# Transformer stack of six residual blocks, with several attention kinds, 512 tokens

A Trainium2 kernel in Tile, and a series of changes to it. Each change is traced through the code, then its result is given.

The residual stream stays in SBUF as eight tiles `self.h` of 128 features by 512 tokens, and `run` passes it through `mixer`, `xattn`, `mlp`, `ffn1`, `mix2`, `ffn2` and `final`. Most weights are loaded by DMA in `wsub` and split into a high and a low `F32R` part, so that `lin` and `nat` build each product from three matmuls accumulated in a PSUM tile. ScalarE does the exponentials, logarithms and high-part copies, while VectorE does the elementwise arithmetic, maxima and scans. Every tile belongs to a tag of a pool with a fixed number of slots, and `T` and `R` take theirs from the per-phase pool `tmp`. Tile derives the semaphores from the reads and writes, so what the author must get right is which rows and columns are used and how long each tile holds its slot.

## The inputs

The reference program's inputs, by name, type and shape:

~~~text
x: float32 [1, 512, 1024]
mem: float32 [1, 256, 1024]
norm_mix_g: float32 [1024]
w_in: float32 [1024, 3096]
fox_b_f: float32 [8]
fox_q_norm_g: float32 [64]
fox_k_norm_g: float32 [64]
gla_w_gate2: float32 [16, 256]
gla_b_gate: float32 [256]
gla_out_norm_g: float32 [512]
w_out: float32 [1024, 1024]
norm_xattn_g: float32 [1024]
norm_mem_g: float32 [1024]
xattn_wq: float32 [1024, 1024]
xattn_wkv: float32 [1024, 2048]
xattn_q_norm_g: float32 [256]
xattn_k_norm_g: float32 [256]
xattn_wo: float32 [1024, 1024]
norm_mlp_g: float32 [1024]
mlp_w1: float32 [1024, 4096]
mlp_w2: float32 [4096, 1024]
ffn1_norm_2: float32 [1, 1024]
ffn1_w1_2: float32 [1, 1024, 2816]
ffn1_w3_2: float32 [1, 1024, 2816]
ffn1_w2_2: float32 [1, 2816, 1024]
mix_norm_2: float32 [1, 1024]
w_in_2: float32 [1, 1024, 6960]
da_lambda_2: float32 [1, 4, 64]
da_head_norm_2: float32 [1, 8, 128]
cmp_pos_2: float32 [1, 2, 32, 64]
cmp_w1_2: float32 [1, 2, 2048, 256]
cmp_w2_2: float32 [1, 2, 256, 64]
w_proj_da_2: float32 [1, 1024, 1024]
w_proj_nsa_2: float32 [1, 1024, 1024]
w_out_2: float32 [1, 1024, 1024]
ffn2_norm_2: float32 [1, 1024]
ffn2_w1_2: float32 [1, 1024, 2816]
ffn2_w3_2: float32 [1, 1024, 2816]
ffn2_w2_2: float32 [1, 2816, 1024]
final_norm_2: float32 [1024]
~~~

## The kernel

This version passes the check below. Parts that the changes do not touch are left out, as marked.

~~~python
from contextlib import ExitStack
import numpy as np
import concourse.bass as bass
import concourse.bacc as bacc
import concourse.tile as tile
from concourse import mybir
from concourse.bass_utils import run_bass_kernel_spmd
F32 = mybir.dt.float32
F32R = mybir.dt.float32r
BF16 = mybir.dt.bfloat16
I32 = mybir.dt.int32
AF = mybir.ActivationFunctionType
OP = mybir.AluOpType
AX = mybir.AxisListType
S = 512
D = 1024
ML = 256
EPS = 1e-6
FF2 = 2816
NEG = -1e30
GCOLS = {}
_c = 0
# ... lines 23 to 27 left out
NGC = _c
class Net:
    def __init__(self, tc, a, dbg=None):
        self.tc, self.nc, self.a = tc, tc.nc, a
        self.dbg = dbg or (lambda *x: None)
    def ps(self, name="lin"):
        return self.psum[name].tile([128, 512], F32, name=name)
    def mm(self, out, lhsT, rhs, start, stop, **kw):
        self.nc.tensor.matmul(out, lhsT, rhs, start=start, stop=stop, **kw)
    def tt(self, out, in0, in1, op):
        self.nc.vector.tensor_tensor(out, in0, in1, op=op)
    def stt(self, out, in0, scalar, in1, op0, op1):
        self.nc.vector.scalar_tensor_tensor(out, in0, scalar, in1, op0=op0, op1=op1)
    def act(self, out, in_, func, **kw):
        self.nc.scalar.activation(out, in_, func, **kw)
    def lo(self, out, full, hi):
        self.tt(out, full, hi.bitcast(F32), OP.subtract)
    def split(self, src, pool, tag, n=512, hring=False, lring=False):
        hi = self.R(n) if hring else pool.tile([128, n], F32R, name=tag + "h")
        lo = self.R(n) if lring else pool.tile([128, n], F32R, name=tag + "l")
        self.act(hi, src, AF.Copy)
        self.lo(lo, src, hi)
        return hi, lo
    def T(self, tag, p=128, n=512):
        return self.tmp.tile([128, 512], F32, name="t" + tag)[:p, :n]
    def R(self, n=512):
        return self.tmp.tile([128, 512], F32R, name="r", bufs=3)[:, :n]
    def gcol(self, name, i=0):
        return self.gc[:, GCOLS[name][0] + i:GCOLS[name][0] + i + 1]
    def wsub(self, ap):
        _, kt, n = ap.shape
        raw = self.wraw.tile([128, 1024], F32, name="wraw")
        r = raw[:, :kt * n].rearrange("p (k n) -> p k n", k=kt)
        self.nc.sync.dma_start(r, ap)
        t = self.wspl.tile([128, 2, 1024], F32R, name="wspl")
        h = t[:, 0, :kt * n]
        l = t[:, 1, :kt * n]
        self.act(h, raw[:, :kt * n], AF.Copy)
        self.lo(l, raw[:, :kt * n], h)
        return h.rearrange("p (k n) -> p k n", k=kt), l.rearrange("p (k n) -> p k n", k=kt)
    def lin(self, w, X, n=S, m=128, k0=0):
        kt = w.shape[1]
        ps = self.ps()
        i = 0
        for c in range(0, kt, 8):
            ke = min(kt, c + 8)
            h, l = self.wsub(w[:, c:ke, :])
            for k in range(ke - c):
                xh, xl = X[c + k]
                self.mm(ps[:m, :n], h[:, k, :], xh, i == 0, False)
                self.mm(ps[:m, :n], h[:, k, :], xl, False, False)
                i += 1
                self.mm(ps[:m, :n], l[:, k, :], xh, False, i == kt)
        return ps
    def nat(self, w, X, ntok, evac):
        W = [self.wsub(w[0]), self.wsub(w[1])]
        for i in range(ntok):
            ps = self.ps()
            sl = slice(i * 128, (i + 1) * 128)
            for k in range(8):
                h, l = W[k // 4]
                xh, xl = X[k]
                self.mm(ps[:, :256], xh[:, sl], h[:, k % 4, :], k == 0, False)
                self.mm(ps[:, :256], xl[:, sl], h[:, k % 4, :], False, False)
                self.mm(ps[:, :256], xh[:, sl], l[:, k % 4, :], False, k == 7)
            evac(i, ps[:, :256])
    def rstd_from(self, ps, n, d, pool, name):
        t = self.T("c", 128, n)
        r = pool.tile([128, n], F32, name=name) if pool else self.T("d", 128, n)
        self.act(t, ps, AF.Ln, scale=1.0 / d, bias=self.eps)
        self.act(r, t, AF.Exp, scale=-0.5)
        return r
    def norm(self, h, g, n=S, natural=False, pool=None, spool=None):
        pool = pool or self.xp
        spool = spool or self.stat
        X = []
        acc = self.T("a", 128, n)
        for k in range(8):
            hi = pool.tile([128, n], F32R, name=f"x{k}h")
            lo = pool.tile([128, n], F32R, name=f"x{k}l")
            self.act(hi, h[k], AF.Copy, scale=self.gcol(g, k))
            self.stt(lo, h[k], self.gcol(g, k), hi.bitcast(F32), OP.mult, OP.subtract)
            X.append((hi, lo))
            sq = acc if k == 0 else self.T("b", 128, n)
            self.act(sq, h[k], AF.Square)
            if k:
                self.tt(acc, acc, sq, OP.add)
        ps = self.ps()
        self.mm(ps[:, :n], self.ones, acc, True, True)
        rb = self.rstd_from(ps[:, :n], n, D, spool, "rstdb")
        if not natural:
            return X, rb
        ps = self.ps()
        m = n // 128
        for i in range(m):
            self.mm(ps[:, i:i + 1], acc[:, i * 128:(i + 1) * 128], self.ones[:, 0:1], True, True)
        rn = self.rstd_from(ps[:, :m], m, D, spool, "rstdn")
        return X, rb, rn
    def residual(self, ps, j, scale=None):
        if scale is None:
            self.tt(self.h[j], ps, self.h[j], OP.add)
        else:
            self.stt(self.h[j], ps, scale, self.h[j], OP.mult, OP.add)
    def softmax(self, ps, n, dst, factor=None, scale=True):
        nm = self.small.tile([128, 1], F32, name="nm")
        self.nc.vector.tensor_reduce(nm, ps, axis=AX.X, op=OP.max, negate=True)
        rs = self.small.tile([128, 1], F32, name="rs")
        self.act(dst, ps, AF.Exp, bias=nm, accum_out=rs)
        ri = self.small.tile([128, 1], F32, name="ri")
        self.nc.vector.reciprocal(ri, rs)
        if factor is not None:
            self.tt(ri, ri, factor, OP.mult)
        if scale:
            self.nc.vector.tensor_scalar(dst, dst, ri, None, op0=OP.mult)
        return ri
    def causal(self, ps, qb):
        n = (qb + 1) * 128
        self.mm(ps[:, qb * 128:n], self.identb, self.maskb, False, True)
    @staticmethod
    def po(qb):
        return 128 * (qb * (qb + 1) // 2)
    def pt(self, P, kb):
        n = (4 - kb) * 128
        ps = self.ps("tr")
        for qb in range(kb, 4):
            self.nc.tensor.transpose(ps[:, (qb - kb) * 128:(qb - kb + 1) * 128],
                                     P[:, self.po(qb) + kb * 128:self.po(qb) + (kb + 1) * 128], self.ident)
        hi = self.ptp.tile([128, 512], F32R, name="pth")
        lo = self.ptp.tile([128, 512], F32R, name="ptl")
        self.act(hi[:, :n], ps[:, :n], AF.Copy)
        self.lo(lo[:, :n], ps[:, :n], hi[:, :n])
        return hi[:, :n], lo[:, :n]
    def move(self, dst, src):
        self.nc.sync.dma_start(dst.bitcast(F32), src.bitcast(F32))
    def stacks(self, hi, lo, pool):
        U = pool.tile([128, 2, 512], F32R, name="qu")
        d = self.move
        d(U[0:64, 0], hi[0:64])
        d(U[64:128, 0], lo[0:64])
        d(U[0:64, 1], lo[64:128])
        d(U[64:128, 1], hi[64:128])
        return U
    def dup(self, t, pool, name):
        U = pool.tile([128, 2, 512], F32R, name=name)
        d = self.move
        for j in range(2):
            for r in range(2):
                d(U[r * 64:(r + 1) * 64, j], t[j * 64:(j + 1) * 64])
        return U
    def fold(self, ps, dst):
        t = self.T("b", 64, 512)
        self.act(t, ps[64:128], AF.Copy)
        self.tt(dst, ps[0:64], t, OP.add)
    def head_norm(self, ps, rb, gain, pool, tag, **kw):
        q = self.T("a", 128, 512)
        self.tt(q, ps, rb, OP.mult)
        sq = self.T("b", 128, 512)
        self.act(sq, q, AF.Square)
        p2 = self.ps()
        self.mm(p2, self.bones, sq, True, True)
        r = self.rstd_from(p2, 512, 64, None, None)
        self.stt(q, q, gain, r, OP.mult, OP.mult)
        return self.split(q, pool, tag, **kw)
    def rope(self, src, dst):
        sw = self.T("b", 128, 512)
        for q in range(4):
            self.nc.sync.dma_start(sw[q * 32:(q + 1) * 32], src[(q ^ 1) * 32:(q ^ 1) * 32 + 32])
        self.tt(sw, sw, self.sint, OP.mult)
        self.tt(dst, src, self.cost, OP.mult)
        self.tt(dst, dst, sw, OP.add)
    def nat_parts(self, ps, scale, hi, lo):
        self.act(hi, ps, AF.Copy, scale=scale)
        self.stt(lo, ps, scale, hi.bitcast(F32), OP.mult, OP.subtract)
    def run(self):
        tc, nc, a = self.tc, self.nc, self.a
        with ExitStack() as ctx:
            def pool(name, bufs, c=ctx):
                return c.enter_context(tc.tile_pool(name=name, bufs=bufs))
            def psum(name, bufs):
                return ctx.enter_context(tc.tile_pool(name="ps" + name, bufs=bufs, space=bass.MemoryType.PSUM))
# ... lines 208 to 212 left out
            self.wspl = pool("wspl", 3)
            self.small = pool("small", 8)
            self.stat = pool("stat", 1)
            self.psum = {"lin": psum("lin", 3), "s": psum("s", 2), "tr": psum("tr", 2), "o": psum("o", 1)}
            self.setup()
            for f in (self.mixer, self.xattn, self.mlp, self.ffn1, self.mix2, self.ffn2):
                with ExitStack() as c2:
                    self.ph = c2
                    self.tmp = pool("tmp", 2, c2)
                    f()
                self.stage(f.__name__)
            with ExitStack() as c2:
                self.tmp = pool("tmp", 2, c2)
                self.final()
    def stage(self, name):
        for k in range(8):
            self.dbg(f"h_{name}", self.h[k], k)
    def setup(self):
        nc, a = self.nc, self.a
        self.h = []
        for k in range(8):
            t = self.hp.tile([128, S], F32, name=f"h{k}")
            nc.sync.dma_start(t, a["xT"][k])
            self.h.append(t)
        self.gc = self.const.tile([128, NGC], F32, name="gc")
        nc.sync.dma_start(self.gc, a["gcols"])
        self.ident = self.const.tile([128, 128], F32, name="ident")
        nc.sync.dma_start(self.ident, a["ident"])
        self.identb = self.const.tile([128, 128], BF16, name="identb")
        nc.vector.tensor_copy(self.identb, self.ident)
        self.bones = self.const.tile([128, 128], F32, name="bones")
        nc.sync.dma_start(self.bones, a["bones"])
        self.maskb = self.const.tile([128, 128], BF16, name="maskb")
        m = self.wraw.tile([128, 1024], F32, name="wraw")
        nc.sync.dma_start(m[:, :128], a["maskneg"])
        nc.vector.tensor_copy(self.maskb, m[:, :128])
        self.ones = self.const.tile([128, 128], F32, name="ones")
        nc.vector.memset(self.ones, 1.0)
        self.eps = self.const.tile([128, 1], F32, name="eps")
        nc.vector.memset(self.eps, EPS)
        self.gx = self.const.tile([128, 3], F32, name="gx")
# ... lines 254 to 256 left out
        self.dah = self.const.tile([128, 8], F32, name="dah")
        c = GCOLS["dah"][0]
        nc.vector.tensor_scalar(self.dah, self.gc[:, c:c + 8], 1.0 - LAM0, None, op0=OP.mult)
    def mixer(self):
        nc, a, tmp = self.nc, self.a, self.tmp
        X, rb, rn = self.norm(self.h, "mix", natural=True)
        y = self.newpool("y", 1, self.ph)
        self.ptp = self.newpool("ptp", 2, self.ph)
        Y = [None] * 8
        ps = self.lin(a["t_misc"][0], X, m=64)
        with ExitStack() as c:
            p1 = self.newpool("fox1", 1, c)
            p2 = self.newpool("fox2", 2, c)
            self.misc = p1.tile([64, 512], F32, name="misc")
            self.tt(self.misc, ps[:64], rb[:64], OP.mult)
            self.fox(X, rb, rn, Y, y, p1, p2)
            self.gla_in(X, rb, y)
        with ExitStack() as c:
            p1 = self.newpool("gla1", 1, c)
            self.gla(X, rb, rn, Y, p1, p1, self.newpool("gla2", 2, c))
            for j in range(8):
                self.residual(self.lin(a["t_wout"][j], Y), j)
    def log_sigmoid(self, src, bias, n, rows):
        tmp = self.tmp
        e = self.T("a", 128, 512)
        m = self.T("b", 128, 512)
        e, m = e[rows, :n], m[rows, :n]
        self.act(e, src, AF.Abs, bias=bias)
        self.act(e, e, AF.Exp, scale=-1.0)
        self.act(e, e, AF.Ln, bias=1.0)
        self.nc.vector.tensor_scalar(m, src, bias, 0.0, op0=OP.add, op1=OP.min)
        self.tt(m, m, e, OP.subtract)
        return m
    def fox(self, X, rb, rn, Y, y, p1, p2):
        nc, a, tmp = self.nc, self.a, self.tmp
        r8 = slice(0, 8)
        ls = self.log_sigmoid(self.misc[0:8], self.gcol("bf")[0:8], 512, r8)
        c = self.T("c", 128, 512)
        on = self.T("d", 8, 512)
        nc.vector.memset(on, 1.0)
        nc.vector.tensor_tensor_scan(c[r8], on, ls, 0.0, op0=OP.mult, op1=OP.add)
        cm = p1.tile([128, 512], F32R, name="cm")
        nc.vector.memset(cm.bitcast(F32), 0.0)
        for r in (0, 64):
            self.act(cm[r:r + 8], c[r8], AF.Copy)
            self.lo(cm[r + 32:r + 40], c[r8], cm[0:8])
        sel = p1.tile([128, 8, 128], F32R, name="sel")
        raw = self.wraw.tile([128, 1024], F32, name="wraw")
        nc.sync.dma_start(raw, a["foxsel"])
        self.act(sel, raw.rearrange("p (h n) -> p h n", h=8), AF.Copy)
        V = p1.tile([128, 4, 8, 2, 64], F32R, name="foxv")
        for g in range(2):
            def evac(i, ps, g=g):
                p = ps.rearrange("p (h d) -> p h d", h=4)
                self.nat_parts(p, rn[:, i:i + 1], V[:, i, 4 * g:4 * g + 4, 0, :], V[:, i, 4 * g:4 * g + 4, 1, :])
            self.nat(a["n_fv"][g], X, 4, evac)
        for t in range(4):
            kh, kl = self.head_norm(self.lin(a["t_fox"][4 + t], X), rb, self.gcol("foxk"), p2, "k", hring=True)
            KD = self.dup(kh, p2, "kd")
            qh, ql = self.head_norm(self.lin(a["t_fox"][t], X), rb, self.gx[:, 0:1], p2, "q", lring=True)
            U = self.stacks(qh, ql, p2)
            yt = self.T("d")
            for j in range(2):
                h = 2 * t + j
                r = slice(64 * j, 64 * j + 64)
                P = p2.tile([128, 1280], F32, name="P")
                for qb in range(4):
                    n = (qb + 1) * 128
                    q = slice(qb * 128, n)
                    ps = self.ps("s")
                    self.mm(ps[:, :n], U[:, j, q], KD[:, j, :n], True, False)
                    self.mm(ps[:, :n], qh[r, q], kl[r, :n], False, False)
                    self.mm(ps[:, :n], sel[r, h, :], cm[r, :n], False, False)
                    self.causal(ps, qb)
                    self.softmax(ps[:, :n], n, P[:, self.po(qb):self.po(qb) + n])
                o = self.ps("o")
                for kb in range(4):
                    th, tl = self.pt(P, kb)
                    self.mm(o[:, kb * 128:], V[:, kb, h], th, kb == 0, False)
                    self.mm(o[:, kb * 128:], V[:, kb, h], tl, False, kb == 3)
                self.fold(o, yt[r])
            self.dbg("fox", yt, t)
            Y[t] = self.split(yt, y, f"y{t}")
    def gla_in(self, X, rb, y):
        nc, a, tmp = self.nc, self.a, self.tmp
        g2 = tmp.tile([64, 256], F32, name="g2")
        nc.sync.dma_start(g2[32:64], a["gate2"])
        rs = self.T("d", 128, 512)
        nc.sync.dma_start(rs, a["reset"])
        self.cs = []
        for i in range(2):
            ps = self.ps()
            self.mm(ps, g2[32:64, i * 128:(i + 1) * 128], self.misc[32:64], True, True)
            ls = self.log_sigmoid(ps, self.gcol("bgate", i), 512, slice(0, 128))
            c = y.tile([128, 512], F32, name=f"cs{i}")
            nc.vector.tensor_tensor_scan(c, rs, ls, 0.0, op0=OP.mult, op1=OP.add)
            self.cs.append(c)
    def gla(self, X, rb, rn, Y, y, p1, p2):
        nc, a, tmp = self.nc, self.a, self.tmp
        V = p1.tile([128, 4, 512], F32, name="glav")
        for g in range(2):
            def evac(i, ps, g=g):
                self.act(V[:, i, g * 256:(g + 1) * 256], ps, AF.Copy, scale=rn[:, i:i + 1])
            self.nat(a["n_gv"][g], X, 4, evac)
        mk = p1.tile([128, 4, 128], I32, name="glamask")
        nc.sync.dma_start(mk, a["glamask"])
        qd, kd, kn, dc = [], [], [], []
        for i in range(2):
            cs = self.cs[i]
            c3 = cs.rearrange("p (n c) -> p n c", c=64)
            q = p1.tile([128, 512], F32, name=f"gq{i}")
# ... lines 368 to 378 left out
            k2 = p1.tile([128, 512], F32, name=f"gk{i}")
            self.tt(k2, k, e, OP.mult)
            kd.append(k2)
            dd = p1.tile([128, 8], F32, name=f"gdc{i}")
# ... lines 383 to 391 left out
            kk = p1.tile([128, 4, 128], F32, name=f"gkn{i}")
# ... lines 393 to 395 left out
        for h in range(4):
            g = p1.tile([128, 512], F32, name=f"gr{h}")
            self.tt(g, self.lin(a["t_gr"][h], X), rb, OP.mult)
            silu.append(g)
        for i in range(2):
            sp = p1.tile([128, 8, 128], F32, name=f"gsp{i}")
# ... lines 402 to 410 left out
            for j in range(2):
# ... lines 412 to 417 left out
                A = p2.tile([128, 4, 128], F32, name="gA")
# ... lines 419 to 428 left out
                og = p2.tile([128, 512], F32, name="go")
# ... lines 430 to 441 left out
    def xattn(self):
# ... lines 443 to 446 left out
        with ExitStack() as c:
            rp = self.newpool("memraw", 1, c)
            mem = []
            for k in range(8):
                t = rp.tile([128, ML], F32, name=f"mem{k}")
                nc.sync.dma_start(t, a["memT"][k])
                mem.append(t)
            M, mrb, mrn = self.norm(mem, "mem", n=ML, natural=True, pool=mp, spool=mp)
        p2 = self.newpool("xa2", 2, self.ph)
        X, rb = self.norm(self.h, "xat")
        Y = []
        def norm256(ws, X, rb, n, gains, tag, pool):
            qs, sqs = [], []
            for w in ws:
                ps = self.lin(w, X, n=n)
                q = self.T("ae"[len(qs)], 128, n)
                self.tt(q, ps[:, :n], rb, OP.mult)
                sq = self.T("bf"[len(qs)], 128, n)
                self.act(sq, q, AF.Square)
                qs.append(q)
                sqs.append(sq)
            p = self.ps()
            self.mm(p[:, :n], self.ones, sqs[0], True, False)
            self.mm(p[:, :n], self.ones, sqs[1], False, True)
            r = self.rstd_from(p[:, :n], n, 256, None, None)
            out = []
            for i, q in enumerate(qs):
                self.stt(q, q, gains[i], r, OP.mult, OP.mult)
                out.append(self.split(q, pool, f"x{tag}p{i}", n))
            return out
        for h in range(4):
            V = p2.tile([128, 2, 2, 256], F32R, name="xv", bufs=1)
            def evac(i, ps):
                self.nat_parts(ps, mrn[:, i:i + 1], V[:, i, 0], V[:, i, 1])
            self.nat(a["n_xv"][h], M, 2, evac)
            K = norm256([a["t_xk"][2 * h + i] for i in range(2)], M, mrb, ML,
                        [self.gcol("xk", i) for i in range(2)], "k", p2)
            Q = norm256([a["t_xq"][2 * h + i] for i in range(2)], X, rb, S,
                        [self.gx[:, 1 + i:2 + i] for i in range(2)], "q", p2)
            P = p2.tile([128, 4, 256], F32, name="xP")
            for qb in range(4):
                q = slice(qb * 128, qb * 128 + 128)
                ps = self.ps("s")
                for i in range(2):
# ... lines 491 to 495 left out
            for m in range(2):
# ... lines 497 to 499 left out
                hi = self.ptp.tile([128, 512], F32R, name="pth")
                lo = self.ptp.tile([128, 512], F32R, name="ptl")
# ... lines 502 to 514 left out
    def mlp(self):
# ... lines 516 to 518 left out
        for half in range(2):
            U = []
# ... lines 521 to 528 left out
    def swiglu(self, g, w1, w3, w2):
# ... lines 530 to 532 left out
        for half in range(2):
            U = []
# ... lines 535 to 546 left out
    def ffn1(self):
        self.swiglu("f1", "t_f1a", "t_f1b", "t_f1c")
    def ffn2(self):
        self.swiglu("f2", "t_f2a", "t_f2b", "t_f2c")
    def mix2(self):
        nc, a, tmp = self.nc, self.a, self.tmp
        X, rb, rn = self.norm(self.h, "mix2", natural=True)
        YD, YN = [], []
        with ExitStack() as c0:
            y = self.newpool("yd", 1, c0)
            z = self.newpool("yn", 1, c0)
            with ExitStack() as c1:
                self.ptp = self.newpool("ptp", 2, c1)
                rp = self.newpool("rope", 1, c1)
                self.cost = rp.tile([128, 512], F32, name="cost")
                nc.sync.dma_start(self.cost, a["cosT"])
                self.sint = rp.tile([128, 512], F32, name="sint")
                nc.sync.dma_start(self.sint, a["sinT"])
                with ExitStack() as c:
                    self.da(X, rb, rn, YD, y, self.newpool("da1", 1, c), self.newpool("da2", 2, c))
                with ExitStack() as c:
                    self.nsa(X, rb, rn, YN, z, self.newpool("ns1", 1, c), c)
            with ExitStack() as c:
                zp = self.newpool("zp", 1, c)
                G = [zp.tile([128, 512], F32, name=f"mg{j}") for j in range(8)]
                for i, (wg, wp, Y) in enumerate((("t_ga", "t_pda", YD), ("t_gb", "t_pns", YN))):
                    Y = [self.split(t, zp, f"z{k}") for k, t in enumerate(Y)]
                    for j, m in enumerate(G):
                        s = self.T("a")
                        self.tt(s, self.lin(a[wg][j], X), rb, OP.mult)
                        self.act(s, s, AF.Sigmoid)
                        ps = self.lin(a[wp][j], Y)
                        if i == 0:
                            self.tt(m, ps, s, OP.mult)
                        else:
                            self.tt(s, ps, s, OP.mult)
                            self.tt(m, m, s, OP.add)
                G = [self.split(m, self.xp, f"x{j}") for j, m in enumerate(G)]
                for j in range(8):
                    self.residual(self.lin(a["t_wo2"][j], G), j)
    def da(self, X, rb, rn, Y, y, p1, p2):
        nc, a, tmp = self.nc, self.a, self.tmp
        lam = p1.tile([128, 4, 64], F32, name="lam")
        nc.sync.dma_start(lam, a["dal"].partition_broadcast(128))
        pr = p1.tile([128, 2, 64], F32, name="lamp")
        l4 = lam.rearrange("p (a b) d -> p a b d", b=2)
        self.tt(pr, l4[:, :, 0], l4[:, :, 1], OP.mult)
        ls = p1.tile([128, 2], F32, name="lams")
        nc.vector.tensor_reduce(ls, pr, axis=AX.X, op=OP.add)
        self.act(ls, ls, AF.Exp)
        nl = p1.tile([128, 1], F32, name="nlam")
        self.tt(nl, ls[:, 1:2], ls[:, 0:1], OP.subtract)
        nc.vector.tensor_scalar(nl, nl, -LAM0, None, op0=OP.add)
        for pair in range(4):
            V = p1.tile([128, 4, 2, 256], F32R, name="dav")
            def evac(i, ps):
                self.nat_parts(ps, rn[:, i:i + 1], V[:, i, 0], V[:, i, 1])
            self.nat(a["n_vda"][pair], X, 4, evac)
            for hh in range(2):
# ... lines 606 to 611 left out
                KD = self.dup(kh, p2, "kd")
# ... lines 613 to 617 left out
                U = self.stacks(qh, ql, p2)
                A = p2.tile([128, 1280], F32, name="P")
                for qb in range(4):
# ... lines 621 to 623 left out
                    for j in range(2):
                        r = slice(64 * j, 64 * j + 64)
                        ps = self.ps("s")
                        self.mm(ps[:, :n], U[:, j, q], KD[:, j, :n], True, False)
                        self.mm(ps[:, :n], qh[r, q], kl[r, :n], False, False)
                        self.causal(ps, qb)
                        P = p2.tile([128, 512], F32, name=f"P{j}")
                        ri = self.softmax(ps[:, :n], n, P[:, :n], factor=nl if j else None, scale=bool(j))
                        Ps.append((P[:, :n], ri))
                    self.stt(A[:, self.po(qb):self.po(qb) + n], Ps[0][0], Ps[0][1], Ps[1][0], OP.mult, OP.add)
                o = self.ps("o")
                dv = slice(hh * 128, hh * 128 + 128)
                for kb in range(4):
                    th, tl = self.pt(A, kb)
                    self.mm(o[:, kb * 128:], V[:, kb, 0, dv], th, kb == 0, False)
                    self.mm(o[:, kb * 128:], V[:, kb, 0, dv], tl, False, False)
                    self.mm(o[:, kb * 128:], V[:, kb, 1, dv], th, False, kb == 3)
                sq = self.T("b", 128, 512)
                self.act(sq, o, AF.Square)
                yt = y.tile([128, 512], F32, name=f"y{h}")
                nc.vector.tensor_scalar(yt, o, self.dah[:, h:h + 1], None, op0=OP.mult)
                p = self.ps()
                self.mm(p, self.ones, sq, True, True)
                r = self.rstd_from(p, 512, 128, None, None)
                self.tt(yt, yt, r, OP.mult)
                self.dbg("da", yt, h)
                Y.append(yt)
    def nsa(self, X, rb, rn, Y, z, p1, ctx):
        nc, a, tmp = self.nc, self.a, self.tmp
        cmask = p1.tile([128, 4, 2, 32], BF16, name="cmask")
        raw = self.wraw.tile([128, 1024], F32, name="wraw")
        nc.sync.dma_start(raw[:, :256], a["cmask"])
        nc.vector.tensor_copy(cmask, raw[:, :256].rearrange("p (a b c) -> p a b c", a=4, b=2))
        cval = p1.tile([128, 4], F32, name="cval")
        nc.sync.dma_start(cval, a["cval"])
        ps = self.lin(a["t_gns"][0], X, m=48)
        gT = self.T("a", 48, 512)
        self.tt(gT, ps[:48], rb[:48], OP.mult)
        ps = self.ps("tr")
        for i in range(4):
            nc.tensor.transpose(ps[:, i * 48:(i + 1) * 48], gT[:, i * 128:(i + 1) * 128], self.ident[:48, :48])
        gate = p1.tile([128, 4, 16, 3], F32, name="gate")
        g2 = gate.rearrange("p a b c -> p (a b c)")
        nc.vector.tensor_scalar(g2, ps[:, :192], -80.0, None, op0=OP.max)
        self.act(g2, g2, AF.Exp, scale=-1.0)
        nc.vector.tensor_scalar(g2, g2, 1.0, None, op0=OP.add)
        nc.vector.reciprocal(g2, g2)
        gv = p1.tile([128, 4, 16], F32, name="gv")
        self.tt(gv, gate[:, :, :, 0], cval[:, :, None].to_broadcast([128, 4, 16]), OP.mult)
        V = p1.tile([128, 4, 2, 2, 2, 64], F32R, name="nsv")
        def evac(i, ps):
            p = ps.rearrange("p (b g d) -> p b g d", b=2, g=2)
            for b in range(2):
                self.nat_parts(p[:, b], rn[:, i:i + 1], V[:, i, b, :, 0, :], V[:, i, b, :, 1, :])
        self.nat(a["n_vsw"][0], X, 4, evac)
        KB = []
# ... lines 680 to 686 left out
        with ExitStack() as c:
            kcT, Vc = self.compress(X, rb, p1, self.newpool("cmp", 1, c))
        p2 = self.newpool("ns2", 2, ctx)
        for t in range(8):
            g = t // 4
            qc = p2.tile([128, 512], F32, name="qc", bufs=1)
            self.stt(qc, self.lin(a["t_qn"][t], X), 0.125, rb, OP.mult, OP.mult)
            q1 = self.T("c", 128, 512)
            self.rope(qc, q1)
            qh, ql = self.split(q1, None, "q", hring=True, lring=True)
            U = self.stacks(qh, ql, p2)
            ps = self.ps("s")
            for qb in range(4):
                q = slice(qb * 128, qb * 128 + 128)
                self.mm(ps[:, qb * 64:qb * 64 + 64], qc[:, q], kcT[:, g], qb == 0, False, skip_group_check=True)
            self.mm(ps[:, :256], self.identb, cmask.rearrange("p a b c -> p (a b c)"), False, True,
                    skip_group_check=True)
            c8 = ps[:, :256].rearrange("p (a c) -> p a c", c=32)
            m8 = self.small.tile([128, 8], F32, name="m8")
            nc.vector.tensor_reduce(m8, c8, axis=AX.X, op=OP.max)
            Pc = p2.tile([128, 8, 32], F32, name="Pc", bufs=1)
            self.tt(Pc, c8, m8[:, :, None].to_broadcast([128, 8, 32]), OP.subtract)
            self.act(Pc, Pc, AF.Exp)
            s8 = self.small.tile([128, 8], F32, name="s8")
            nc.vector.tensor_reduce(s8, Pc, axis=AX.X, op=OP.add)
            nc.vector.reciprocal(s8, s8)
            self.tt(s8.rearrange("p (a b) -> p a b", b=2), s8.rearrange("p (a b) -> p a b", b=2),
                    gv[:, :, 2 * t:2 * t + 2], OP.mult)
            self.tt(Pc, Pc, s8[:, :, None].to_broadcast([128, 8, 32]), OP.mult)
            ps = self.ps("tr")
            for qb in range(4):
                nc.tensor.transpose(ps[:64, qb * 128:(qb + 1) * 128],
                                    Pc[:, 2 * qb:2 * qb + 2].rearrange("p b c -> p (b c)"), self.ident)
            ch = p2.tile([64, 512], F32R, name="cth", bufs=1)
            cl = p2.tile([64, 512], F32R, name="ctl", bufs=1)
            self.act(ch, ps[:64], AF.Copy)
            self.lo(cl, ps[:64], ch)
            yt = z.tile([128, 512], F32, name=f"yn{t}")
            for j in range(2):
                h = 2 * t + j
                o = self.ps("o")
                r = slice(32 * j, 32 * j + 32)
                self.mm(o, Vc[r, g], ch[r], True, False)
                self.mm(o, Vc[r, g], cl[r], False, False)
                for b in range(2):
                    kh, kl = KB[b]
                    P = p2.tile([128, 1280], F32, name="P")
                    for qb in range(4):
                        n = (qb + 1) * 128
                        q = slice(qb * 128, n)
                        ps = self.ps("s")
                        self.mm(ps[:, :n], U[:, j, q], kh[:, g, :n], True, False)
# ... lines 739 to 749 left out
    def compress(self, X, rb, p1, p2):
        nc, a = self.nc, self.a
        out = []
        for i in range(2):
            k0 = self.T("a", 128, 512)
            self.tt(k0, self.lin(a["t_c4"][i], X), rb, OP.mult)
            B = p2.tile([128, 16, 2, 32], F32, name="cB")
            nc.vector.memset(B, 0.0)
            pos = p2.tile([128, 16], F32, name="cpos")
            nc.sync.dma_start(pos, a["cpos"][i])
            sh = p2.tile([128, 2, 512], F32, name="csh")
# ... lines 761 to 766 left out
            for c in range(4):
                w = self.wraw.tile([128, 1024], F32, name="wraw")
                w3 = w.rearrange("p (k n) -> p k n", k=4)
                nc.sync.dma_start(w3, a["cw1"][i][:, 4 * c:4 * c + 4])
                for k in range(4):
                    for m in range(2):
# ... lines 773 to 775 left out
            H = []
            for m in range(2):
                x = p2.tile([128, 64], F32, name="cx")
                nc.vector.tensor_copy(x, pss[m][:, :64])
                u = p2.tile([128, 64], F32, name="cu")
                self.tt(u, x, x, OP.mult)
                nc.vector.tensor_scalar(u, u, 0.044715, 1.0, op0=OP.mult, op1=OP.add)
                self.tt(u, u, x, OP.mult)
                nc.vector.tensor_scalar(u, u, -50.0, None, op0=OP.max)
                self.act(u, u, AF.Exp, scale=-2.0 * float(np.sqrt(2.0 / np.pi)))
                nc.vector.tensor_scalar(u, u, 1.0, None, op0=OP.add)
                nc.vector.reciprocal(u, u)
                hh = p2.tile([128, 2, 2, 32], F32, name=f"ch{m}")
# ... lines 789 to 792 left out
            w2 = p2.tile([128, 2, 128], F32, name="cw2")
            nc.sync.dma_start(w2, a["cw2"][i])
            if i == 0:
                ps = self.ps("s")
                for m in range(2):
                    self.mm(ps[:, :64], w2[:, m], H[m][:, :, 0], m == 0, m == 1)
                kc = p1.tile([128, 2, 64], F32, name="kcT")
                nc.vector.memset(kc, 0.0)
                for j in range(2):
                    nc.vector.tensor_copy(kc[64 * j:64 * j + 64, :, 32 * j:32 * j + 32],
                                          ps[64 * j:64 * j + 64, :64].rearrange("p (g n) -> p g n", g=2))
                out.append(kc)
            else:
                Vc = p1.tile([64, 2, 2, 64], F32R, name="vc")
                for g in range(2):
                    ps = self.ps("s")
                    for m in range(2):
                        self.mm(ps[:64, :64], H[m][:, g].rearrange("p r n -> p (r n)"), w2[:, m, :64], m == 0, m == 1)
                    self.act(Vc[:, g, 0], ps[:64, :64], AF.Copy)
                    self.lo(Vc[:, g, 1], ps[:64, :64], Vc[:, g, 0])
                out.append(Vc)
        return out
    def final(self):
        nc, tmp = self.nc, self.tmp
        acc = self.T("a", 128, S)
        for k in range(8):
            sq = acc if k == 0 else self.T("b", 128, S)
            self.act(sq, self.h[k], AF.Square)
            if k:
                self.tt(acc, acc, sq, OP.add)
        ps = self.ps()
        self.mm(ps, self.ones, acc, True, True)
        rb = self.rstd_from(ps, S, D, None, None)
        for k in range(8):
            self.stt(self.h[k], self.h[k], self.gcol("fin", k), rb, OP.mult, OP.mult)
            nc.sync.dma_start(self.a["out"][k], self.h[k])
LAM0 = 0.8 - 0.6 * float(np.exp(-0.3 * 0))
def _tiles(w):
    k, n = w.shape
    return np.ascontiguousarray(w.reshape(k // 128, 128, n // 128, 128).transpose(2, 1, 0, 3))
def _nat(w):
    return np.ascontiguousarray(w.reshape(2, 4, 128, w.shape[1] // 256, 256).transpose(3, 0, 2, 1, 4))
def _cols(v):
    return v.reshape(-1, 128).T
def _consts():
    f = np.float32
    c = {}
    c["ident"] = np.eye(128, dtype=f)
    b = np.zeros((128, 128), f)
    b[:64, :64] = 1
    b[64:, 64:] = 1
    c["bones"] = b
    i = np.arange(128)
    c["maskneg"] = np.where(i[None, :] <= i[:, None], 0.0, NEG).astype(f)
    sel = np.zeros((128, 8, 128), f)
    for h in range(8):
        sel[h::32, h] = -1
    c["foxsel"] = sel.reshape(128, 1024)
    ok = (i[:, None] <= i[None, :]) & (i[:, None] // 64 == i[None, :] // 64)
    c["glamask"] = np.ascontiguousarray(np.broadcast_to(ok[:, None, :], (128, 4, 128))).astype(np.int32)
    t = np.arange(S)
# ... lines 854 to 861 left out
    valid = (n[None, :] * 16 + 31 <= t[:, None]) & (n[None, :] < 31)
    m = np.where(valid, 0.0, NEG).astype(f).reshape(4, 128, 1, 32)
    c["cmask"] = np.ascontiguousarray(np.broadcast_to(m, (4, 128, 2, 32)).transpose(1, 0, 2, 3)).reshape(128, 256)
    c["cval"] = np.ascontiguousarray((t >= 31).astype(f).reshape(4, 128).T)
    return c
def layout(inputs):
    g = {k: np.asarray(v) for k, v in inputs.items()}
    f = np.float32
    A = _consts()
# ... lines 871 to 921 left out
def kernel(**inputs):
    A = layout(inputs)
    nc = bacc.Bacc("TRN2", target_bir_lowering=False, num_devices=1)
    aps = {n: nc.dram_tensor("in_" + n, v.shape, mybir.dt.from_np(v.dtype), kind="ExternalInput").ap()
           for n, v in A.items()}
    aps["out"] = nc.dram_tensor("outT", (8, 128, S), F32, kind="ExternalOutput").ap()
    with tile.TileContext(nc) as tc:
        Net(tc, aps).run()
    r = run_bass_kernel_spmd(nc, [{"in_" + n: v for n, v in A.items()}], core_ids=[0])
    return np.ascontiguousarray(r.results[0]["outT"].reshape(D, S).T).reshape(1, S, D)
~~~

## The check

Each version is built for the chip and then run in the instruction-level simulator with its race detector on. The run must end, and the outputs must be finite and agree with the reference within bounds. A version can fail by a data race (a PSUM bank conflict among them), a semaphore race, a deadlock, NaN or inf, wrong values, a read of memory that it has not written, or a refusal by the build. The simulator fills memory that was never written with NaN and refuses most reads of bytes that still belong to an earlier tile. Tile gives a tile its slot at its first write; tiles of one tag take their slots in the order in which the code first writes them, while other ready work may be reordered; a deadlock over slots is found when the kernel is built.

## Change 1, to the kernel above

~~~diff
--- before.py
+++ after.py
@@ -640,7 +640,7 @@
                     self.mm(o[:, kb * 128:], V[:, kb, 1, dv], th, False, kb == 3)
                 sq = self.T("b", 128, 512)
                 self.act(sq, o, AF.Square)
-                yt = y.tile([128, 512], F32, name=f"y{h}")
+                yt = self.T("d", 128, 512)
                 nc.vector.tensor_scalar(yt, o, self.dah[:, h:h + 1], None, op0=OP.mult)
                 p = self.ps()
                 self.mm(p, self.ones, sq, True, True)
@@ -664,8 +664,7 @@
             nc.tensor.transpose(ps[:, i * 48:(i + 1) * 48], gT[:, i * 128:(i + 1) * 128], self.ident[:48, :48])
         gate = p1.tile([128, 4, 16, 3], F32, name="gate")
         g2 = gate.rearrange("p a b c -> p (a b c)")
-        nc.vector.tensor_scalar(g2, ps[:, :192], -80.0, None, op0=OP.max)
-        self.act(g2, g2, AF.Exp, scale=-1.0)
+        self.act(g2, ps[:, :192], AF.Exp, scale=-1.0)
         nc.vector.tensor_scalar(g2, g2, 1.0, None, op0=OP.add)
         nc.vector.reciprocal(g2, g2)
         gv = p1.tile([128, 4, 16], F32, name="gv")
~~~

The change makes `yt` in `da` a `self.T("d", 128, 512)` tile instead of a separately named tile of pool `y`, and lets the gate's `Exp` in `nsa` read `ps[:, :192]` without the clamp at -80. Two things are to be checked: whether every `yt` appended to `Y` can keep its slot until the merge in `mix2` reads it, and whether `gate` stays finite for every logit.

`yt = self.T("d", 128, 512)` writes a tile of tag `td` in `tmp`, which has two slots. `Y.append(yt)` keeps it until `mix2` runs `Y = [self.split(t, zp, f"z{k}") for k, t in enumerate(Y)]`. After `yt`, each head's `rstd_from` writes another `td` tile, `r`. In head 0 they fill both slots, and `self.tt(yt, yt, r, OP.mult)` frees only that of `r`. Head 1's `yt` takes it, and head 1's `r` needs a third slot.

Head 1's `yt` waits for that `r`. Head 0's `yt` waits for the split, which writes into `zp`, opened on the space that `ptp` gives back after all heads. Head 2's `yt` queues behind `r`, so its `o`, the one slot of that PSUM tag, stays held and later heads cannot finish with `ptp`. The circle is closed, and the build deadlocks.

At the gate, `Exp` leaves the fp32 range for a logit below about -88.7, which the clamp prevented. That can show only when the kernel runs, so the deadlock is met first.

Verdict: it deadlocks.

Result: the version deadlocked.

~~~text
DeadlockException: Deadlock detected!
Tile td_9692 (needed by I-9694, InstActivation from kernel.py::42) is waiting for a slot of tag 'td' (without tag= or offset=, a tile's tag is its name) of pool 'tmp' (bufs=2); all of that tag's slots are held by td_9432, td_9687.
Tile tc_10102 (needed by I-10109, InstTensorTensor from kernel.py::38) is waiting for a slot of tag 'tc' (without tag= or offset=, a tile's tag is its name) of pool 'tmp' (bufs=2); all of that tag's slots are held by tc_10065, tc_9691.
Tile wspl_10498 (needed by I-10499, InstActivation from kernel.py::42) is waiting for a slot of tag 'wspl' (without tag= or offset=, a tile's tag is its name) of pool 'wspl' (bufs=3); all of that tag's slots are held by wspl_10328, wspl_10333, wspl_10448.
[cut]
~~~

## Change 2, to the kernel above

~~~diff
--- before.py
+++ after.py
@@ -326,7 +326,7 @@
                     ps = self.ps("s")
                     self.mm(ps[:, :n], U[:, j, q], KD[:, j, :n], True, False)
                     self.mm(ps[:, :n], qh[r, q], kl[r, :n], False, False)
-                    self.mm(ps[:, :n], sel[r, h, :], cm[r, :n], False, False)
+                    self.mm(ps[:, :n], sel[:, h, :], cm[:, :n], False, False)
                     self.causal(ps, qb)
                     self.softmax(ps[:, :n], n, P[:, self.po(qb):self.po(qb) + n])
                 o = self.ps("o")
~~~

In `fox`, the matmul that adds the forget-gate term to the scores now takes all 128 partitions of `sel` and `cm` instead of the 64-partition slice `r`. Two things are to be checked: whether the rows of `sel[:, h, :]` that hold -1 select each part of `cm` exactly once, and whether every row of `cm` in the contraction has been written with a finite value.

In `_consts`, `sel[h::32, h] = -1` fills rows h, 32+h, 64+h and 96+h for head h. In `fox`, the loop `for r in (0, 64):` writes the high part of `c` to rows 0-7 and 64-71 of `cm`, and the low part to rows 32-39 and 96-103. The slice `r` of 64 partitions meets one high and one low row, which gives -c for each key. The new operands `sel[:, h, :]` and `cm[:, :n]` meet both copies, so the contraction adds the high part twice and the low part twice, which is -2c.

The memset of `cm.bitcast(F32)` covers all 128 rows before the copies write 32 of them. The other 96 rows are zero, so every term is finite and no NaN arises.

`c` is the running sum that `tensor_tensor_scan` makes of log-sigmoids, so it differs from key to key. `softmax` cancels only what is equal for all keys of a row, and the surplus -c is not. All eight heads weight their keys wrongly, and the output is wrong.

Verdict: it gives wrong values.

Result: the version gave wrong values.

~~~text
output 0 (1, 512, 1024): relative error 5.750e-01 (under 2e-2 is asked for); farthest at (0, 445, 297): -2.2160966396331787 for 2.8874969482421875
~~~

## Change 3, to the kernel above

~~~diff
--- before.py
+++ after.py
@@ -702,12 +702,12 @@
             self.mm(ps[:, :256], self.identb, cmask.rearrange("p a b c -> p (a b c)"), False, True,
                     skip_group_check=True)
             c8 = ps[:, :256].rearrange("p (a c) -> p a c", c=32)
-            m8 = self.small.tile([128, 8], F32, name="m8")
+            m8 = self.small.tile([128, 8], F32, name="m8", bufs=2)
             nc.vector.tensor_reduce(m8, c8, axis=AX.X, op=OP.max)
             Pc = p2.tile([128, 8, 32], F32, name="Pc", bufs=1)
             self.tt(Pc, c8, m8[:, :, None].to_broadcast([128, 8, 32]), OP.subtract)
             self.act(Pc, Pc, AF.Exp)
-            s8 = self.small.tile([128, 8], F32, name="s8")
+            s8 = self.small.tile([128, 8], F32, name="s8", bufs=2)
             nc.vector.tensor_reduce(s8, Pc, axis=AX.X, op=OP.add)
             nc.vector.reciprocal(s8, s8)
             self.tt(s8.rearrange("p (a b) -> p a b", b=2), s8.rearrange("p (a b) -> p a b", b=2),
~~~

The change gives the `m8` and `s8` tiles of the compressed softmax in `nsa` two slots each, in place of the eight that pool `small` provides by default. Two things are to be checked: whether each `s8` has its last reader, the multiply into `Pc`, before its slot is needed two heads later, and whether each `m8` is likewise released after the subtraction into `Pc`.

`s8` is written by a `tensor_reduce` over `Pc`, then changed in place by `reciprocal` and by the multiply with `gv`. Its last reader is `self.tt(Pc, Pc, s8[:, :, None].to_broadcast([128, 8, 32]), OP.mult)`. The four transposes of the same head read `Pc` after that multiply, and `Pc` has `bufs=1`, so the next head cannot write its `Pc` before them. When head t+2 reduces its own `Pc` into `s8`, heads t and t+1 have therefore both finished with theirs, and a slot is free.

`m8` is written by the `tensor_reduce` over `c8` and read once, by the subtraction into `Pc`. Head t+2 may reduce early, while its `Pc` still waits, and it then needs the `m8` slot of head t. That subtraction waits for head t's scores and `m8` and for the transposes of head t-1, all of which stand earlier in the code and need no later `m8`. No circle can form, and the values are the same with two slots as with eight.

Verdict: it passes the check.

Result: the version passed the check.

## Change 4, to the kernel above

~~~diff
--- before.py
+++ after.py
@@ -295,15 +295,14 @@
         on = self.T("d", 8, 512)
         nc.vector.memset(on, 1.0)
         nc.vector.tensor_tensor_scan(c[r8], on, ls, 0.0, op0=OP.mult, op1=OP.add)
-        cm = p1.tile([128, 512], F32R, name="cm")
+        cm = p1.tile([64, 512], F32R, name="cm")
         nc.vector.memset(cm.bitcast(F32), 0.0)
-        for r in (0, 64):
-            self.act(cm[r:r + 8], c[r8], AF.Copy)
-            self.lo(cm[r + 32:r + 40], c[r8], cm[0:8])
-        sel = p1.tile([128, 8, 128], F32R, name="sel")
+        self.act(cm[0:8], c[r8], AF.Copy)
+        self.lo(cm[32:40], c[r8], cm[0:8])
+        sel = p1.tile([64, 8, 128], F32R, name="sel")
         raw = self.wraw.tile([128, 1024], F32, name="wraw")
-        nc.sync.dma_start(raw, a["foxsel"])
-        self.act(sel, raw.rearrange("p (h n) -> p h n", h=8), AF.Copy)
+        nc.sync.dma_start(raw[:64], a["foxsel"])
+        self.act(sel, raw[:64].rearrange("p (h n) -> p h n", h=8), AF.Copy)
         V = p1.tile([128, 4, 8, 2, 64], F32R, name="foxv")
         for g in range(2):
             def evac(i, ps, g=g):
@@ -326,7 +325,7 @@
                     ps = self.ps("s")
                     self.mm(ps[:, :n], U[:, j, q], KD[:, j, :n], True, False)
                     self.mm(ps[:, :n], qh[r, q], kl[r, :n], False, False)
-                    self.mm(ps[:, :n], sel[r, h, :], cm[r, :n], False, False)
+                    self.mm(ps[:, :n], sel[:, h, :], cm[:, :n], False, False)
                     self.causal(ps, qb)
                     self.softmax(ps[:, :n], n, P[:, self.po(qb):self.po(qb) + n])
                 o = self.ps("o")
@@ -640,7 +639,7 @@
                     self.mm(o[:, kb * 128:], V[:, kb, 1, dv], th, False, kb == 3)
                 sq = self.T("b", 128, 512)
                 self.act(sq, o, AF.Square)
-                yt = y.tile([128, 512], F32, name=f"y{h}")
+                yt = self.T("d", 128, 512)
                 nc.vector.tensor_scalar(yt, o, self.dah[:, h:h + 1], None, op0=OP.mult)
                 p = self.ps()
                 self.mm(p, self.ones, sq, True, True)
@@ -664,8 +663,7 @@
             nc.tensor.transpose(ps[:, i * 48:(i + 1) * 48], gT[:, i * 128:(i + 1) * 128], self.ident[:48, :48])
         gate = p1.tile([128, 4, 16, 3], F32, name="gate")
         g2 = gate.rearrange("p a b c -> p (a b c)")
-        nc.vector.tensor_scalar(g2, ps[:, :192], -80.0, None, op0=OP.max)
-        self.act(g2, g2, AF.Exp, scale=-1.0)
+        self.act(g2, ps[:, :192], AF.Exp, scale=-1.0)
         nc.vector.tensor_scalar(g2, g2, 1.0, None, op0=OP.add)
         nc.vector.reciprocal(g2, g2)
         gv = p1.tile([128, 4, 16], F32, name="gv")
@@ -689,22 +687,25 @@
         p2 = self.newpool("ns2", 2, ctx)
         for t in range(8):
             g = t // 4
-            qc = p2.tile([128, 512], F32, name="qc", bufs=1)
+            qc = p2.tile([128, 512], F32, name="qc")
             self.stt(qc, self.lin(a["t_qn"][t], X), 0.125, rb, OP.mult, OP.mult)
             q1 = self.T("c", 128, 512)
             self.rope(qc, q1)
             qh, ql = self.split(q1, None, "q", hring=True, lring=True)
             U = self.stacks(qh, ql, p2)
             ps = self.ps("s")
+            c4 = ps[:, :256].rearrange("p (a b c) -> p a b c", a=4, b=2)
             for qb in range(4):
                 q = slice(qb * 128, qb * 128 + 128)
-                self.mm(ps[:, qb * 64:qb * 64 + 64], qc[:, q], kcT[:, g], qb == 0, False, skip_group_check=True)
-            self.mm(ps[:, :256], self.identb, cmask.rearrange("p a b c -> p (a b c)"), False, True,
-                    skip_group_check=True)
+                for j in range(2):
+                    r = slice(64 * j, 64 * j + 64)
+                    self.mm(c4[:, qb, j], qc[r, q], kcT[r, g], qb + j == 0, False, skip_group_check=True)
+                self.mm(ps[:, qb * 64:qb * 64 + 64], self.identb, cmask[:, qb].rearrange("p b c -> p (b c)"),
+                        False, qb == 3, skip_group_check=True)
             c8 = ps[:, :256].rearrange("p (a c) -> p a c", c=32)
             m8 = self.small.tile([128, 8], F32, name="m8")
             nc.vector.tensor_reduce(m8, c8, axis=AX.X, op=OP.max)
-            Pc = p2.tile([128, 8, 32], F32, name="Pc", bufs=1)
+            Pc = p2.tile([128, 8, 32], F32, name="Pc")
             self.tt(Pc, c8, m8[:, :, None].to_broadcast([128, 8, 32]), OP.subtract)
             self.act(Pc, Pc, AF.Exp)
             s8 = self.small.tile([128, 8], F32, name="s8")
@@ -717,8 +718,8 @@
             for qb in range(4):
                 nc.tensor.transpose(ps[:64, qb * 128:(qb + 1) * 128],
                                     Pc[:, 2 * qb:2 * qb + 2].rearrange("p b c -> p (b c)"), self.ident)
-            ch = p2.tile([64, 512], F32R, name="cth", bufs=1)
-            cl = p2.tile([64, 512], F32R, name="ctl", bufs=1)
+            ch = p2.tile([64, 512], F32R, name="cth")
+            cl = p2.tile([64, 512], F32R, name="ctl")
             self.act(ch, ps[:64], AF.Copy)
             self.lo(cl, ps[:64], ch)
             yt = z.tile([128, 512], F32, name=f"yn{t}")
@@ -781,7 +782,6 @@
                 self.tt(u, x, x, OP.mult)
                 nc.vector.tensor_scalar(u, u, 0.044715, 1.0, op0=OP.mult, op1=OP.add)
                 self.tt(u, u, x, OP.mult)
-                nc.vector.tensor_scalar(u, u, -50.0, None, op0=OP.max)
                 self.act(u, u, AF.Exp, scale=-2.0 * float(np.sqrt(2.0 / np.pi)))
                 nc.vector.tensor_scalar(u, u, 1.0, None, op0=OP.add)
                 nc.vector.reciprocal(u, u)
@@ -796,11 +796,8 @@
                 ps = self.ps("s")
                 for m in range(2):
                     self.mm(ps[:, :64], w2[:, m], H[m][:, :, 0], m == 0, m == 1)
-                kc = p1.tile([128, 2, 64], F32, name="kcT")
-                nc.vector.memset(kc, 0.0)
-                for j in range(2):
-                    nc.vector.tensor_copy(kc[64 * j:64 * j + 64, :, 32 * j:32 * j + 32],
-                                          ps[64 * j:64 * j + 64, :64].rearrange("p (g n) -> p g n", g=2))
+                kc = p1.tile([128, 2, 32], F32, name="kcT")
+                nc.vector.tensor_copy(kc, ps[:, :64].rearrange("p (g n) -> p g n", g=2))
                 out.append(kc)
             else:
                 Vc = p1.tile([64, 2, 2, 64], F32R, name="vc")
@@ -844,10 +841,11 @@
     c["bones"] = b
     i = np.arange(128)
     c["maskneg"] = np.where(i[None, :] <= i[:, None], 0.0, NEG).astype(f)
-    sel = np.zeros((128, 8, 128), f)
+    sel = np.zeros((64, 8, 128), f)
     for h in range(8):
-        sel[h::32, h] = -1
-    c["foxsel"] = sel.reshape(128, 1024)
+        sel[h, h] = -1
+        sel[32 + h, h] = -1
+    c["foxsel"] = sel.reshape(64, 1024)
     ok = (i[:, None] <= i[None, :]) & (i[:, None] // 64 == i[None, :] // 64)
     c["glamask"] = np.ascontiguousarray(np.broadcast_to(ok[:, None, :], (128, 4, 128))).astype(np.int32)
     t = np.arange(S)
~~~

The change halves `cm` and `sel` to 64 partitions, splits the compressed scores by head, packs `kcT`, drops two clamps, deepens some `ns2` buffers and takes `yt` in `da` from `self.T("d", 128, 512)`. Two things are to be checked: whether each `yt` in `Y` can keep its slot until the merge reads it, and whether the start flags leave each `c4` block exactly its score plus `cmask`.

After its `o`, each head of `da` now writes two tiles of tag `td`, which has two slots in `tmp`: `yt`, then `r` in `rstd_from`. Only `r` is finished by `self.tt(yt, yt, r, OP.mult)`, since `Y.append(yt)` keeps `yt` for the split in `mix2`. Head 0 leaves one slot taken, head 1's `yt` takes the other, and head 1's `r` finds none.

The split writes into `zp`, on space that `ptp` gives back after the heads. Head 2's `yt` stands behind `r` in the tag's order, so head 2's `o` keeps the single slot of its PSUM tag, later heads cannot release `ptp`, and the split never runs. The build deadlocks.

The start flag `qb + j == 0` is true once. By the PSUM page of the Trainium skill it clears the bank's bits, so the other seven `c4` blocks overwrite, and each `cmask` matmul adds to 64 columns already set. As far as the start flags go, the blocks are right. Without its clamp, the `Exp` in `compress` overflows for `u` below about -55.6, but that needs a run, and the build stops first.

Verdict: it deadlocks.

Result: the version deadlocked.

~~~text
DeadlockException: Deadlock detected!
Tile td_9690 (needed by I-9692, InstActivation from kernel.py::42) is waiting for a slot of tag 'td' (without tag= or offset=, a tile's tag is its name) of pool 'tmp' (bufs=2); all of that tag's slots are held by td_9430, td_9685.
Tile tc_10100 (needed by I-10107, InstTensorTensor from kernel.py::38) is waiting for a slot of tag 'tc' (without tag= or offset=, a tile's tag is its name) of pool 'tmp' (bufs=2); all of that tag's slots are held by tc_10063, tc_9689.
Tile wspl_10496 (needed by I-10497, InstActivation from kernel.py::42) is waiting for a slot of tag 'wspl' (without tag= or offset=, a tile's tag is its name) of pool 'wspl' (bufs=3); all of that tag's slots are held by wspl_10326, wspl_10331, wspl_10446.
[cut]
~~~

## Change 5, on top of change 3

~~~diff
--- before.py
+++ after.py
@@ -30,6 +30,7 @@
     def __init__(self, tc, a, dbg=None):
         self.tc, self.nc, self.a = tc, tc.nc, a
         self.dbg = dbg or (lambda *x: None)
+        self.mark = lambda n: None
     def ps(self, name="lin"):
         return self.psum[name].tile([128, 512], F32, name=name)
     def mm(self, out, lhsT, rhs, start, stop, **kw):
@@ -97,6 +98,34 @@
         self.act(t, ps, AF.Ln, scale=1.0 / d, bias=self.eps)
         self.act(r, t, AF.Exp, scale=-0.5)
         return r
+    def rsqrt(self, ps, m, d):
+        v, l, r, t, o = (self.small.tile([128, 8], F32, name="rq" + x, bufs=2)[:, :m] for x in "vlrto")
+        self.nc.vector.tensor_scalar(v, ps, 1.0 / d, EPS, op0=OP.mult, op1=OP.add)
+        self.act(l, v, AF.Ln)
+        self.act(r, l, AF.Exp, scale=-0.5)
+        self.stt(t, r, -0.5, r, OP.mult, OP.mult)
+        self.tt(t, t, v, OP.mult)
+        self.stt(o, t, 1.5, r, OP.add, OP.mult)
+        return o
+    def token_rsqrt(self, sqs, n, d, sel):
+        c = sel.shape[1]
+        m = n // 128
+        ps = self.ps()
+        for i in range(m):
+            for z, sq in enumerate(sqs):
+                self.mm(ps[:, i * c:(i + 1) * c], sq[:, i * 128:(i + 1) * 128], sel, z == 0, z == len(sqs) - 1)
+        return self.rsqrt(ps[:, :m * c], m * c, d)
+    def spread(self, r, n, c):
+        ps = self.ps()
+        w = 128 // c
+        if c > 1:
+            e = self.T("d")
+            self.nc.vector.tensor_copy(e.rearrange("p (c w) -> p c w", w=w),
+                                       r[:, :, None].to_broadcast([128, n // w, w]))
+        for i in range(n // 128):
+            l = e[:, i * 128:(i + 1) * 128] if c > 1 else r[:, i:i + 1].to_broadcast([128, 128])
+            self.mm(ps[:, i * 128:(i + 1) * 128], l, self.ident, True, True)
+        return ps[:, :n]
     def norm(self, h, g, n=S, natural=False, pool=None, spool=None):
         pool = pool or self.xp
         spool = spool or self.stat
@@ -112,16 +141,13 @@
             self.act(sq, h[k], AF.Square)
             if k:
                 self.tt(acc, acc, sq, OP.add)
-        ps = self.ps()
-        self.mm(ps[:, :n], self.ones, acc, True, True)
-        rb = self.rstd_from(ps[:, :n], n, D, spool, "rstdb")
+        rs = self.token_rsqrt([acc], n, D, self.ones[:, 0:1])
+        rb = spool.tile([128, n], F32, name="rstdb")
+        self.act(rb, self.spread(rs, n, 1), AF.Copy)
         if not natural:
             return X, rb
-        ps = self.ps()
-        m = n // 128
-        for i in range(m):
-            self.mm(ps[:, i:i + 1], acc[:, i * 128:(i + 1) * 128], self.ones[:, 0:1], True, True)
-        rn = self.rstd_from(ps[:, :m], m, D, spool, "rstdn")
+        rn = spool.tile([128, n // 128], F32, name="rstdn")
+        self.nc.vector.tensor_copy(rn, rs)
         return X, rb, rn
     def residual(self, ps, j, scale=None):
         if scale is None:
@@ -183,9 +209,7 @@
         self.tt(q, ps, rb, OP.mult)
         sq = self.T("b", 128, 512)
         self.act(sq, q, AF.Square)
-        p2 = self.ps()
-        self.mm(p2, self.bones, sq, True, True)
-        r = self.rstd_from(p2, 512, 64, None, None)
+        r = self.spread(self.token_rsqrt([sq], 512, 64, self.bones[:, 0:128:64]), 512, 2)
         self.stt(q, q, gain, r, OP.mult, OP.mult)
         return self.split(q, pool, tag, **kw)
     def rope(self, src, dst):
@@ -219,10 +243,12 @@
                 with ExitStack() as c2:
                     self.ph = c2
                     self.tmp = pool("tmp", 2, c2)
+                    self.mark(f.__name__)
                     f()
                 self.stage(f.__name__)
             with ExitStack() as c2:
                 self.tmp = pool("tmp", 2, c2)
+                self.mark("final")
                 self.final()
     def stage(self, name):
         for k in range(8):
@@ -273,7 +299,9 @@
             self.gla_in(X, rb, y)
         with ExitStack() as c:
             p1 = self.newpool("gla1", 1, c)
+            self.mark("gla")
             self.gla(X, rb, rn, Y, p1, p1, self.newpool("gla2", 2, c))
+            self.mark("wout")
             for j in range(8):
                 self.residual(self.lin(a["t_wout"][j], Y), j)
     def log_sigmoid(self, src, bias, n, rows):
@@ -465,10 +493,7 @@
                 self.act(sq, q, AF.Square)
                 qs.append(q)
                 sqs.append(sq)
-            p = self.ps()
-            self.mm(p[:, :n], self.ones, sqs[0], True, False)
-            self.mm(p[:, :n], self.ones, sqs[1], False, True)
-            r = self.rstd_from(p[:, :n], n, 256, None, None)
+            r = self.spread(self.token_rsqrt(sqs, n, 256, self.ones[:, 0:1]), n, 1)
             out = []
             for i, q in enumerate(qs):
                 self.stt(q, q, gains[i], r, OP.mult, OP.mult)
@@ -563,11 +588,14 @@
                 self.sint = rp.tile([128, 512], F32, name="sint")
                 nc.sync.dma_start(self.sint, a["sinT"])
                 with ExitStack() as c:
+                    self.mark("da")
                     self.da(X, rb, rn, YD, y, self.newpool("da1", 1, c), self.newpool("da2", 2, c))
                 with ExitStack() as c:
+                    self.mark("nsa")
                     self.nsa(X, rb, rn, YN, z, self.newpool("ns1", 1, c), c)
             with ExitStack() as c:
                 zp = self.newpool("zp", 1, c)
+                self.mark("merge")
                 G = [zp.tile([128, 512], F32, name=f"mg{j}") for j in range(8)]
                 for i, (wg, wp, Y) in enumerate((("t_ga", "t_pda", YD), ("t_gb", "t_pns", YN))):
                     Y = [self.split(t, zp, f"z{k}") for k, t in enumerate(Y)]
@@ -687,6 +715,7 @@
         with ExitStack() as c:
             kcT, Vc = self.compress(X, rb, p1, self.newpool("cmp", 1, c))
         p2 = self.newpool("ns2", 2, ctx)
+        self.mark("nsa_heads")
         for t in range(8):
             g = t // 4
             qc = p2.tile([128, 512], F32, name="qc", bufs=1)
~~~

The change computes most normalisation factors per token with `token_rsqrt` and a refinement step, then broadcasts them over partitions through matmuls against `ident` in `spread`; it also adds no-op `mark` calls. Two things are to be checked: whether `spread` puts each token's and head's factor in the right column and rows, and whether the `lin`, `rq` and `td` slots are released before their tags need them again.

In `token_rsqrt` the squares are `lhsT`, so tokens land on partitions. With `self.bones[:, 0:128:64]`, column 2i sums rows 0-63 and column 2i+1 rows 64-127 for token block i. A later start clears bits, not finished sums. In `spread` the factor, repeated along 128 columns, is `lhsT` and `self.ident` moves, so column 128i+n holds the factor of token 128i+n. With `c` of 2, `e` repeats each factor 64 times, which gives each head its own 64 rows.

`lin` has three slots. The sums are read only into `v`, and the spread tile only by the `rb` copy or by `stt`, before another `self.ps()`. Each `rq` tag has two slots, and its last reader, in `rsqrt`, `spread` or the copy to `rn`, precedes the next `rsqrt`. `e` is read only by four matmuls, so `yt` in `fox` finds a `td` slot.

The ten `rq` slots of 32 bytes add 320 bytes to `small`. The version it starts from has twelve fewer `m8` and `s8` slots than the kernel above, 384 bytes, so the pools fit.

Verdict: it passes the check.

Result: the version passed the check.
